# A change to a kernel

A Trainium2 kernel in raw Bass. Each change is traced through the code before it is run; then its result is given, and at the end why.

## The inputs

From the reference program:

~~~python
D_MODEL = 1024
BATCH = 1
SEQ = 256
DEPTH = 2
CHUNK = 64
N_EVEN = (DEPTH + 1) // 2
N_ODD = DEPTH // 2
D_POOL = D_MODEL // 2
N_POOL_GROUPS = 4
POOL_WINDOWS = (2, 4, 8, 16)
D_POOL_GROUP = D_POOL // N_POOL_GROUPS
D_CONV = D_MODEL - D_POOL
CONV_WIDTH = 31
D_EVEN_IN = D_POOL + 2 * D_CONV
HEAD_DIM = 64
D_ATTN = D_MODEL // 2
N_ATTN_HEADS = D_ATTN // HEAD_DIM
D_SC = D_MODEL - D_ATTN
SC_WIDTH = 3
Q_BLOCK = 128
D_ODD_IN = 3 * D_ATTN + N_ATTN_HEADS + 3 * D_SC
D_FF = 2816
N_EXPERTS = 8
TOP_K = 2
D_EXPERT = 3584
NORM_EPS = 1e-6
kernel_name = "hybrid_pool_conformer_fox_shortconv_moe"
_drawn_inputs = setup_inputs
def setup_inputs(seed: int = 0) -> dict:
    key = jax.random.key(seed)
    ks = iter(jax.random.split(key, 32))
    def nrm(shape, scale):
        return jax.random.normal(next(ks), shape, jnp.float32) * scale
    def gain(shape):
        return 1.0 + nrm(shape, 0.05)
    E, O = N_EVEN, N_ODD
    head_offsets = jnp.linspace(1.0, 4.0, N_ATTN_HEADS, dtype=jnp.float32)
    return {
        "x": nrm((BATCH, SEQ, D_MODEL), 1.0),
        "ev_norm_mix": gain((E, D_MODEL)),
        "ev_w_in": nrm((E, D_MODEL, D_EVEN_IN), D_MODEL ** -0.5),
        "pool_w": nrm((E, N_POOL_GROUPS, D_POOL_GROUP, D_POOL_GROUP), D_POOL_GROUP ** -0.5),
        "pool_scale": gain((E, D_POOL)),
        "conv_dw_w": nrm((E, CONV_WIDTH, D_CONV), CONV_WIDTH ** -0.5),
        "conv_dw_b": nrm((E, D_CONV), 0.02),
        "conv_ln_g": gain((E, D_CONV)),
        "conv_ln_b": nrm((E, D_CONV), 0.02),
        "ev_w_out": nrm((E, D_POOL + D_CONV, D_MODEL), (D_POOL + D_CONV) ** -0.5),
        "ev_norm_ffn": gain((E, D_MODEL)),
        "ffn_w_gate": nrm((E, D_MODEL, D_FF), D_MODEL ** -0.5),
        "ffn_w_up": nrm((E, D_MODEL, D_FF), D_MODEL ** -0.5),
        "ffn_w_down": nrm((E, D_FF, D_MODEL), D_FF ** -0.5),
        "od_norm_mix": gain((O, D_MODEL)),
        "od_w_in": nrm((O, D_MODEL, D_ODD_IN), D_MODEL ** -0.5),
        "forget_bias": head_offsets[None, :] + nrm((O, N_ATTN_HEADS), 0.1),
        "q_norm_g": gain((O, HEAD_DIM)),
        "k_norm_g": gain((O, HEAD_DIM)),
        "sc_conv_w": nrm((O, SC_WIDTH, D_SC), SC_WIDTH ** -0.5),
        "od_w_out": nrm((O, D_ATTN + D_SC, D_MODEL), (D_ATTN + D_SC) ** -0.5),
        "od_norm_ffn": gain((O, D_MODEL)),
        "router_w": nrm((O, D_MODEL, N_EXPERTS), D_MODEL ** -0.5),
        "router_b": nrm((O, N_EXPERTS), 0.01),
        "moe_w_gate": nrm((O, N_EXPERTS, D_MODEL, D_EXPERT), D_MODEL ** -0.5),
        "moe_w_up": nrm((O, N_EXPERTS, D_MODEL, D_EXPERT), D_MODEL ** -0.5),
        "moe_w_down": nrm((O, N_EXPERTS, D_EXPERT, D_MODEL), D_EXPERT ** -0.5),
    }
def setup_inputs(seed=0):
    import zlib
    import numpy as np
    out = dict(_drawn_inputs(seed))
    spreads = {}
    factors = {'conv_ln_b': 3.723, 'q_norm_g': 4.146, 'k_norm_g': 4.582, 'router_b': 3.09}
    for name, (base, spread) in spreads.items():
        noise = np.random.default_rng([zlib.crc32(name.encode()), seed]).standard_normal(out[name].shape)
        drawn = base * np.exp(spread * noise) if base else spread * noise
        out[name] = __import__('jax').numpy.asarray(drawn.astype(out[name].dtype))
    for name, factor in factors.items():
        out[name] = (out[name] * factor).astype(out[name].dtype)
    return out
~~~

## The kernel

This version passes the check below. Parts that the changes do not touch are left out, as marked.

~~~python
from contextlib import ExitStack
import concourse.bass as bass
from concourse import mybir
F32 = mybir.dt.float32
F32R = mybir.dt.float32r
I32 = mybir.dt.int32
ALU = mybir.AluOpType
ACT = mybir.ActivationFunctionType
AX = mybir.AxisListType
P = 128
UNIT = 2048
RING = 14
HALF = UNIT // 2
SPLITS = 4
AHEAD = 3
EPS = 1e-6
WINDOWS = (2, 4, 8, 16)
NEG = -1.0e30
def build_trunk(nc, a, out):
    T, D = a["x"].shape[1:]
    TT, DT = T // P, D // P
    C = a["pool_scale"].shape[1]
    CT = C // P
    TAPS = a["conv_dw_w"].shape[1]
    STAPS = a["sc_conv_w"].shape[1]
    F = a["ffn_w_gate"].shape[2]
    NH = a["forget_bias"].shape[1]
    HD = a["q_norm_g"].shape[1]
    NE = a["router_w"].shape[2]
    FE = a["moe_w_gate"].shape[3]
    PADC, PADS, PADP = TAPS - 1, STAPS - 1, max(WINDOWS) - 1
    FB = F // 256
    EB = FE // 512
    def cols_unit(w, c0):
        return w[:, c0:c0 + 256].rearrange("(k p) n -> p k n", p=P), DT, 256
    def half_unit(w, k0, c0):
        return w[k0 * P:(k0 + 4) * P, c0:c0 + 512].rearrange("(k p) n -> p k n", p=P), 4, 512
    def rows_unit(w, k0):
        return w[k0 * P:(k0 + 2) * P, :].rearrange("(k p) n -> p k n", p=P), 2, D
# ... lines 40 to 42 left out
    E_IN = 0
    E_OUT = len(units)
    units += [rows_unit(a["ev_w_out"][0], 2 * m) for m in range(DT // 2)]
    FFN = len(units)
# ... lines 47 to 56 left out
    O_IN = len(units)
# ... lines 58 to 61 left out
    O_Q, O_K, O_V, O_SX, O_SC, O_SB = O_IN, O_IN + 2, O_IN + 4, O_IN + 6, O_IN + 8, O_IN + 10
    O_OUT = len(units)
    units += [rows_unit(a["od_w_out"][0], 2 * m) for m in range(DT // 2)]
    MOE = len(units)
# ... lines 66 to 78 left out
    with ExitStack() as ctx:
        def sb(name, shape, dt=F32):
            return ctx.enter_context(nc.sbuf_tensor(name, shape, dt))
        def sem(name):
            return ctx.enter_context(nc.semaphore(name))
        FR = 64 + NH
        HR = 32 + 2 * NH
# ... lines 86 to 90 left out
        xhi = sb("xhi", [P, DT, T], F32R)
        xlo = sb("xlo", [P, DT, T], F32R)
        hhi = sb("hhi", [P, 2, 512], F32R)
        hlo = sb("hlo", [P, 2, 512], F32R)
        ohi = hhi[:, :, :].rearrange("p a (b t) -> p (a b) t", t=T)
        olo = hlo[:, :, :].rearrange("p a (b t) -> p (a b) t", t=T)
        wfhi = hlo[:, :, :].rearrange("p a b -> p (a b)")[:, 0:DT * FR].rearrange("p (k r) -> p k r", r=FR)
        wflo = sb("wflo", [P, DT, FR], F32R)
        heads = hhi[0:HR, :, :].rearrange("p a b -> p (a b)")
        split_rows = sb("split_rows", [P, 2, T], F32R)
        fsum = split_rows[0:FR, 0, :]
        fneg = split_rows[0:FR, 1, :]
        dispT = split_rows[:, 0, :].rearrange("p (t s) -> p t s", t=TT)
        rqT = hlo[0:HR, :, :].rearrange("p a b -> p (a b)")[:, DT * FR:DT * FR + T]
        yhi, ylo = (x[:, :, P:T].rearrange("p (h c) n -> p h c n", h=2) for x in (xhi, xlo))
        ARENA = 6152
        arena = sb("arena", [P, ARENA])
        class Phase:
            def __init__(self):
                self.at = 0
            def take(self, *dims):
                n = 1
                for x in dims:
                    n *= x
                flat = arena[:, self.at:self.at + n]
                self.at += n
                assert self.at <= ARENA
                if len(dims) == 1:
                    return flat
                if len(dims) == 2:
                    return flat.rearrange("p (a b) -> p a b", a=dims[0])
                return flat.rearrange("p (a b c) -> p a b c", a=dims[0], b=dims[1])
        even = Phase()
        upad = even.take(CT, PADC + T)
        cacc = even.take(CT, T)
# ... lines 126 to 150 left out
        act = hrT[:, 0:4, :].rearrange("p (a b) t -> p a (b t)", a=2)
        ehid = hrT[:, 4:8, :].rearrange("p (a b) t -> p a (b t)", a=2)
        lg = moe.take(TT, 12, NE)
        ss = sb("ss", [P, 4, TT])
        rstd = sb("rstd", [P, 4, TT])
        vrow = cacc[:, 0, 0:P]
        drow = cacc[:, 1, 0:P]
        vcol = sb("vcol", [P, P])
        dcol = sb("dcol", [P, P])
        ident = sb("ident", [P, P])
        ones = sb("ones", [P, T])
        headmean = sb("headmean", [P, P // HD])
        lnmean = sb("lnmean", [P, P])
        before = sb("before", [P, P])
        identw = sb("identw", [P, 3 * P], F32R)
        causal = sb("causal", [P, 3 * P], F32R)
        pick = sb("pick", [FR, NH], F32R)
        eps = sb("eps", [P, 1])
        iota = sb("iota", [P, T])
# ... lines 170 to 183 left out
        bank = [ctx.enter_context(nc.psum_tensor(f"bank{i}", [P, 512], F32)) for i in range(8)]
# ... lines 185 to 203 left out
        xhi_ready = sem("xhi_ready")
        xlo_ready = sem("xlo_ready")
        sig_ready = sem("sig_ready")
        u_ready = sem("u_ready")
        xpad_ready = sem("xpad_ready")
        pool_step = sem("pool_step")
        pooled_ready = sem("pooled_ready")
        poolmix_done = sem("poolmix_done")
        conv_step = sem("conv_step")
        conv_ready = sem("conv_ready")
        mean_done = sem("mean_done")
        xc_ready = sem("xc_ready")
        csq_ready = sem("csq_ready")
        cvar_done = sem("cvar_done")
        crms_ready = sem("crms_ready")
        crstd_ready = sem("crstd_ready")
        cn_ready = sem("cn_ready")
        cout_ready = sem("cout_ready")
        resid_ready = sem("resid_ready")
# ... lines 223 to 292 left out
        SCW = n
        NV = n + STAPS * CT
        ND = TAPS * CT
        def col(name, k):
            i = rows[name][0] + k
            return vcol[:, i:i + 1]
        norms = ("ev_norm_mix", "ev_norm_ffn", "od_norm_mix")
        VECTORS, SMALL = 16 * (len(rows) + 2), 16 * (8 + FR // NH)
        def view(u, k):
            return ring[:, u % RING, :].rearrange("p (k n) -> p k n", k=k)
        def half_shape(u):
            k = (units[u] if u < MOE else (None, (4 if expert_units[(u - MOE) % PER][2] is not None else 2)))[1]
            return (DT, P) if k == DT else (k // 2, UNIT // k)
        def raw_half(u, h):
            k, n_ = half_shape(u)
            if k == DT:
                return view(u, DT)[:, :, h * P:(h + 1) * P]
            return ring[:, u % RING, h * HALF:(h + 1) * HALF].rearrange("p (k n) -> p k n", k=k)
        def split_half(part, u, h):
            return part[:, (2 * u + h) % SPLITS, :].rearrange("p (k n) -> p k n", k=half_shape(u)[0])
        SHORT_BANKS = (7, 0, 1, 7)
        LOADS_PER = 16 * (PER // RING)
        ROUTER_STEPS = 2 + 2 * TT + 1
        def split_hi(eng, x, i=None):
            u, h = x // 2, x % 2
            if h == 0:
                eng.wait_ge(loaded[u % RING], 16 * (u // RING + 1) + (0 if i is None else i * LOADS_PER))
            if x >= SPLITS:
                eng.wait_ge(half_done, x - SPLITS + 1 + (0 if i is None else i * 2 * PER))
            eng.activation(split_half(whi, u, h), raw_half(u, h), ACT.Copy).then_inc(hi_ready, 1)
        def split_lo(eng, x, i=None):
            u, h = x // 2, x % 2
            eng.wait_ge(hi_ready, x + 1 + (0 if i is None else i * 2 * PER))
            eng.tensor_tensor(split_half(wlo, u, h), raw_half(u, h), split_half(whi, u, h).bitcast(F32),
                              ALU.subtract).then_inc(lo_ready, 1)
        def run(eng, expert):
            with eng.Fori(0, NE - 1) as i:
                expert(i, False)
            eng.wait_ge(over_ready, 1)
            more = eng.value_load(over[0:1, 0:1], min_val=0, max_val=1)
            with eng.If(more == 1):
                with eng.Fori(NE - 1, 2 * NE - 1) as i:
                    expert(i, False)
                expert(2 * NE - 1, True)
            with eng.Else():
                expert(NE - 1, True)
# ... lines 339 to 360 left out
            def load_expert(i, e, j):
                name, k0, c0 = expert_units[j]
                u = MOE + j
                if c0 is None:
                    src = a[name][0][e, k0 * P:(k0 + 2) * P, :].rearrange("(k p) n -> p k n", p=P)
                else:
                    src = a[name][0][e, k0 * P:(k0 + 4) * P, c0:c0 + 512].rearrange("(k p) n -> p k n", p=P)
                sp.wait_ge(lo_ready, i * (2 * PER) + 2 * (u - RING + 1))
                sp.dma_start(view(u, 2 if c0 is None else 4), src).then_inc(loaded[u % RING], 16)
# ... lines 370 to 382 left out
        def _(pool):
            n = [0]
            def chain(ins):
                n[0] += 1
                ins.then_inc(pool_const, 1)
                pool.wait_ge(pool_const, n[0])
# ... lines 389 to 416 left out
            m = [0]
            def step(ins):
                m[0] += 1
                ins.then_inc(pool_step, 1)
                pool.wait_ge(pool_step, m[0])
            L = PADP + T
            pool.wait_ge(u_ready, 2)
            pool.wait_ge(xpad_ready, 2)
            step(pool.tensor_tensor(winA[:, :, 1:L], xpad[:, :, 1:L], xpad[:, :, 0:L - 1], ALU.add))
# ... lines 426 to 429 left out
            for g in range(CT):
                w = (winA if g % 2 == 0 else winB)[:, g, PADP:L]
                step(pool.tensor_tensor(w, w, rcount[:, g, :], ALU.mult))
                pool.tensor_tensor(w, w, xpad[:, g, PADP:L], ALU.subtract).then_inc(pooled_ready, 1)
                pool.wait_ge(pooled_ready, g + 1)
            pool.wait_ge(half_done, 2 * O_IN)
            pool.memset(wfhi.bitcast(F32), 0.0).then_inc(wide_ready, 1)
            pool.memset(wflo[:, :, :].bitcast(F32), 0.0).then_inc(wide_ready, 1)
            chain(pool.memset(heads.bitcast(F32), 0.0))
            for k, r in enumerate((0, 32)):
# ... lines 440 to 443 left out
        def _(s):
            cursor = [0]
            def splits_to(n_):
                while cursor[0] < n_:
                    split_hi(s, cursor[0])
                    cursor[0] += 1
            def after_half(n_):
                splits_to(n_ + AHEAD)
                s.wait_ge(half_done, n_)
            def squares(k):
                for t in range(TT):
                    if k:
                        s.wait_ge(resid_ready, 4 * (k - 1) + 2 * t + 2)
                    s.activation(normed[:, t, :], resid[:, t, :], ACT.Square, accum_out=ss[:, k, t:t + 1]).then_inc(sq_done, 1)
                s.wait_ge(sq_done, TT * (k + 1))
                s.activation(ss[:, k, :], ss[:, k, :], ACT.Sqrt, bias=eps[:, 0:1], scale=1.0 / D).then_inc(rms_ready, 1)
            def gain(k):
                for d in range(DT):
                    if d % 2 == 0:
                        s.wait_ge(turned, 4 * k + d // 2 + 1)
                    s.activation(xhi[:, d, :], bank[d // 2][:, (d % 2) * T:(d % 2 + 1) * T], ACT.Copy,
                                 scale=col(norms[k], d)).then_inc(xhi_ready, 1)
            s.wait_ge(pool_const, 1)
            s.wait_ge(x_loaded, 16)
            squares(0)
            splits_to(SPLITS)
            s.wait_ge(vec_ready, 2)
            gain(0)
            for j in range(2):
                after_half(2 * (E_IN + 2 * j + 2))
                s.activation(sig[:, j, :], bank[5 + 2 * j][:, :], ACT.Sigmoid).then_inc(sig_ready, 1)
            s.wait_ge(consts, 6)
            for j in range(2):
                after_half(2 * (E_IN + 5 + j))
                s.activation(xpad[:, 2 * j:2 * j + 2, PADP:], bank[j][:, :].rearrange("p (c t) -> p c t", c=2),
                             ACT.Copy).then_inc(xpad_ready, 1)
            splits_to(2 * E_OUT + SPLITS)
            for g in range(CT):
                s.wait_ge(poolmix_done, g // 2 + 1)
                s.activation(xhi[:, g, :], bank[2 + g // 2][:, (g % 2) * T:(g % 2 + 1) * T], ACT.Copy,
                             scale=col("pool_scale", g)).then_inc(xhi_ready, 1)
            splits_to(2 * E_OUT + 2 * SPLITS)
            for j in range(CT):
                s.wait_ge(xc_ready, j + 1)
                s.activation(csq[:, j, :], cacc[:, j, :], ACT.Square).then_inc(csq_ready, 1)
            s.wait_ge(cvar_done, 1)
            s.activation(crms[:, 0, :], bank[5][:, 0:T], ACT.Sqrt, bias=eps[:, 0:1]).then_inc(crms_ready, 1)
            for j in range(CT):
                s.wait_ge(cn_ready, j + 1)
                s.activation(csq[:, j, :], cacc[:, j, :], ACT.Silu, bias=col("conv_ln_b", j),
                             scale=col("conv_ln_g", j)).then_inc(cout_ready, 1)
                s.wait_ge(cout_ready, j + 1)
                s.activation(xhi[:, CT + j, :], csq[:, j, :], ACT.Copy).then_inc(xhi_ready, 1)
            XE = 2 * DT
            squares(1)
            splits_to(2 * FFN + SPLITS)
            gain(1)
            for j in range(FB):
                after_half(2 * (ffn_gate[j] + 1))
                if j >= 2:
                    s.wait_ge(hid_ready, j - 1)
                s.activation(gated[:, j % 2, :], bank[4 + j % 2][:, :], ACT.Silu).then_inc(silu_ready, 1)
                splits_to(2 * (ffn_up[j] + 1) + AHEAD)
                s.wait_ge(hid_ready, j + 1)
                if j >= 2:
                    s.wait_ge(half_done, 2 * (ffn_down[j - 2] + 1))
                s.activation(hhi[:, j % 2, :], hidden[:, j % 2, :], ACT.Copy).then_inc(hhi_ready, 1)
            splits_to(2 * O_IN)
            squares(2)
# ... lines 513 to 515 left out
            for r in (0, 64):
                s.activation(wfhi[:, :, r:r + NH], wf[:, :, :], ACT.Copy).then_inc(wf_hi, 1)
            gain(2)
            s.wait_ge(f_step, 2)
            s.activation(fl[0:FR, 2, :], fl[0:FR, 1, :], ACT.Exp, scale=-1.0).then_inc(f_act, 1)
            s.wait_ge(f_act, 1)
            s.activation(fl[0:FR, 3, :], fl[0:FR, 2, :], ACT.Ln, bias=1.0).then_inc(f_act, 1)
# ... lines 523 to 529 left out
            s.wait_ge(rq_turned, 1)
            s.activation(rqT, bank[3][0:HR, 0:T], ACT.Copy).then_inc(rqhi_ready, 1)
            after_half(2 * (O_V + 2))
            for t in range(TT):
                s.activation(v[:, t, :], bank[t][:, :], ACT.Copy).then_inc(v_ready, 1)
            for j in range(2):
                after_half(2 * (O_SX + j + 1))
                s.wait_ge(qk_ready, j + 1)
                s.activation(sxs[:, 2 * j:2 * j + 2, :], bank[j][:, :].rearrange("p (c t) -> p c t", c=2),
                             ACT.Copy).then_inc(sx_copied, 1)
            def attention_hi(i):
                h, q = i // 2, i % 2
                r = (h % 2) * HD
                s.wait_ge(o_done, i + 1)
                s.activation(ohi[r:r + HD, h // 2, q * P:(q + 1) * P], bank[2 + i % 2][r:r + HD, 0:P],
                             ACT.Copy).then_inc(o_hi, 1)
            def short_part(j):
                s.wait_ge(short_ready, j + 1)
                s.activation(xhi[:, CT + j, :], sacc[:, j, :], ACT.Copy).then_inc(short_hi, 1)
            for i in range(2 * NH + 2):
                if i < 2 * NH:
# ... lines 551 to 571 left out
            def gathered_hi(k):
                for h in range(2):
                    s.wait_ge(gathered, 2 * k + h + 1)
                    s.activation(xhi[:, 4 * h:4 * h + 4, 0:P], bank[(7, 1)[h]][:, :].rearrange("p (c t) -> p c t", c=4),
                                 ACT.Copy).then_inc(ehi_ready, 1)
            gathered_hi(0)
            def expert(i, last):
                mine = [2 * MOE + AHEAD]
                def more(n_):
                    while mine[0] < min(2 * MOE + n_, 2 * (MOE + PER) + (0 if last else AHEAD)):
                        split_hi(s, mine[0], i)
                        mine[0] += 1
                def after(n_):
                    more(n_ + AHEAD)
                    s.wait_ge(half_done, i * (2 * PER) + 2 * MOE + n_)
# ... lines 587 to 600 left out
                for h in range(2):
                    s.activation(yhi[:, h, :, :], bank[4 + h][:, :].rearrange("p (c n) -> p c n", c=4), ACT.Copy,
                                 scale=gslot[:, 0:1]).then_inc(yhi_ready, 1)
            run(s, expert)
        @block.tensor
        def _(pe):
            def product(dst, lhs, rhs, start, stop):
                pe.matmul(dst, lhs[0], rhs[0], start=start, stop=False)
                pe.matmul(dst, lhs[0], rhs[1], start=False, stop=False)
                return pe.matmul(dst, lhs[1], rhs[0], start=False, stop=stop)
            def halves(u, i=None):
                for h in range(2):
                    x = 2 * u + h
                    pe.wait_ge(lo_ready, x + 1 + (0 if i is None else i * 2 * PER))
                    yield h, split_half(whi, u, h), split_half(wlo, u, h)
            def cols_half(u, c, wh, wl, b, tiles_before=None):
                for k in range(DT):
                    if tiles_before is not None:
                        pe.wait_ge(xlo_ready, tiles_before + k + 1)
                    mm = product(bank[b][:, c * T:(c + 1) * T], (wh[:, k, :], wl[:, k, :]),
                                 (xhi[:, k, :], xlo[:, k, :]), k == 0, k == DT - 1)
                mm.then_inc(half_done, 1)
            def cols_product(u, b, tiles_before=None):
                for c, wh, wl in halves(u):
                    cols_half(u, c, wh, wl, b, tiles_before if c == 0 else None)
            def rows_product(u, lhs, first, last):
                for k, wh, wl in halves(u):
                    for t in range(TT):
                        for h in range(2):
                            cols = slice(h * 512, (h + 1) * 512)
                            mm = product(bank[2 * t + h][:, :], lhs(k, t), (wh[:, 0, cols], wl[:, 0, cols]),
                                         first and k == 0, last and k == 1)
                            if last and k == 1 and (t, h) != (TT - 1, 1):
                                mm.then_inc(sum_done, 1)
                    mm.then_inc(half_done, 1)
            def turn(k):
                for b in range(4):
                    for c in range(2):
                        for t in range(TT):
                            d = 2 * b + c
                            if d == 0:
                                pe.wait_ge(normed_ready, TT * (k if k < 3 else 4) + t + 1)
                            mm = pe.transpose(bank[b][:, c * T + t * P:c * T + (t + 1) * P],
                                              normed[:, t, d * P:(d + 1) * P], ident[:, :])
                    mm.then_inc(turned, 1)
            def out_product(u0, ms, tiles_before=None, source=(xhi, xlo)):
                for m in ms:
                    if tiles_before is not None:
                        pe.wait_ge(xlo_ready, tiles_before + 2 * m + 2)
                    rows_product(u0 + m, lambda k, t: tuple(x[:, 2 * m + k, t * P:(t + 1) * P] for x in source),
                                 m == 0, m == DT // 2 - 1)
            pe.wait_ge(pool_const, 3)
            pe.wait_ge(vectors_loaded, VECTORS)
            pe.transpose(bank[7][:, 0:NV], vrow[0:NV, :], ident[0:NV, 0:NV]).then_inc(vec_turned, 1)
            pe.transpose(bank[6][:, 0:ND], drow[0:ND, :], ident[0:ND, 0:ND]).then_inc(vec_turned, 1)
            turn(0)
            pe.wait_ge(vec_ready, 2)
            for m, b in enumerate((4, 5, 6, 7, 0, 1)):
                cols_product(E_IN + m, b, 0 if m == 0 else None)
            pe.wait_ge(small_loaded, SMALL)
            for g in range(CT):
                pe.wait_ge(pooled_ready, g + 1)
                w = (winA if g % 2 == 0 else winB)[:, g, PADP:]
                mm = pe.matmul(bank[2 + g // 2][:, (g % 2) * T:(g % 2 + 1) * T], poolw[:, g, :], w, start=True, stop=True)
                if g % 2:
                    mm.then_inc(poolmix_done, 1)
            pe.wait_ge(xlo_ready, DT + CT)
            out_product(E_OUT, range(CT // 2))
            pe.wait_ge(conv_ready, 4)
            for j in range(CT):
                mm = pe.matmul(bank[4][:, 0:T], lnmean[:, :], cacc[:, j, :], start=(j == 0), stop=(j == CT - 1))
            mm.then_inc(mean_done, 1)
            for j in range(CT):
                pe.wait_ge(csq_ready, j + 1)
                mm = pe.matmul(bank[5][:, 0:T], lnmean[:, :], csq[:, j, :], start=(j == 0), stop=(j == CT - 1))
            mm.then_inc(cvar_done, 1)
            out_product(E_OUT, range(CT // 2, DT // 2), DT)
            pe.wait_ge(resid_ready, 4)
            turn(1)
            for j in range(FB + 1):
                if j < FB:
                    if j >= 2:
                        pe.wait_ge(hid_ready, j - 1)
                    cols_product(ffn_gate[j], 4 + j % 2, 2 * DT if j == 0 else None)
                    cols_product(ffn_up[j], 6 + j % 2)
                if j >= 1:
# ... lines 687 to 699 left out
            def v_half(u, h, wh, wl):
                for k in range(2):
                    for t in range(TT):
                        kk = 4 * u + 2 * h + k
                        mm = product(bank[t][:, :], tuple(x[:, kk, t * P:(t + 1) * P] for x in (xhi, xlo)),
                                     (wh[:, k, :], wl[:, k, :]), kk == 0, kk == DT - 1)
                mm.then_inc(half_done, 1)
# ... lines 707 to 724 left out
            def spread_rq(m):
                if m >= 2:
                    pe.wait_ge(qk_ready, m - 1)
                for c in range(2):
                    mm = pe.matmul(bank[2 + m % 2][:, c * T:(c + 1) * T], heads[:, (2 * m + c) * P:(2 * m + c + 1) * P], rqT,
                                   start=True, stop=True)
                mm.then_inc(spread, 1)
# ... lines 732 to 755 left out
            def turn_probs(i):
                nk = (i % 2 + 1) * P
                pe.wait_ge(p_ready, i + 1)
                if i >= 1:
                    pe.wait_ge(pT_ready, i)
                for c in range(nk // P):
                    mm = pe.transpose(bank[6][:, c * P:(c + 1) * P], probs[:, i % 2, c * P:(c + 1) * P], ident[:, :])
                mm.then_inc(pT_done, 1)
            def attend(i):
                h, q = i // 2, i % 2
                r = (h % 2) * HD
                pe.wait_ge(pT_ready, i + 1)
                if i >= 2:
                    pe.wait_ge(o_lo, i - 1)
                for c in range(q + 1):
                    mm = pe.matmul(bank[2 + i % 2][r:r + HD, 0:P], v[:, c, h * HD:(h + 1) * HD],
                                   probsT[:, i % 2, c * P:(c + 1) * P], start=(c == 0), stop=(c == q))
                mm.then_inc(o_done, 1)
# ... lines 774 to 807 left out
            def gather(k):
                pe.wait_ge(disp_ready, 2 * k + 2)
                for h in range(2):
                    for c in range(4):
                        for t in range(TT):
                            d = 4 * h + c
                            mm = pe.matmul(bank[(7, 1)[h]][:, c * P:(c + 1) * P], normed[:, t, d * P:(d + 1) * P],
                                           disp[:, t, :], start=(t == 0), stop=(t == TT - 1))
                    mm.then_inc(gathered, 1)
# ... lines 817 to 820 left out
                def up_product(j, b):
                    for g in range(2):
                        for h, wh, wl in halves(MOE + j + g, i):
                            for k in range(2):
                                kk = 4 * g + 2 * h + k
                                mm = product(bank[b][:, :], (xhi[:, kk, 0:P], xlo[:, kk, 0:P]),
                                             (wh[:, k, :], wl[:, k, :]), kk == 0, kk == DT - 1)
                            mm.then_inc(half_done, 1)
# ... lines 829 to 879 left out
        def _(d):
            cursor = [0]
            def splits_to(n_):
                while cursor[0] < n_:
                    split_lo(d, cursor[0])
                    cursor[0] += 1
            def after_half(n_):
                splits_to(n_ + AHEAD)
                d.wait_ge(half_done, n_)
            for g, w in enumerate(WINDOWS):
                if g == 0:
                    d.wait_ge(pool_const, 4)
                d.tensor_scalar(rcount[:, g, :], iota[:, :], 1.0, float(w), ALU.add, ALU.min).then_inc(dve_const, 1)
            for g in range(CT):
                d.wait_ge(dve_const, g + 1)
                d.reciprocal(rcount[:, g, :], rcount[:, g, :]).then_inc(dve_const, 1)
            d.wait_ge(vec_turned, 2)
            d.tensor_copy(vcol[:, 0:NV], bank[7][:, 0:NV]).then_inc(vec_ready, 1)
            d.tensor_copy(dcol[:, 0:ND], bank[6][:, 0:ND]).then_inc(vec_ready, 1)
            def normalize(k):
                d.wait_ge(rms_ready, k + 1)
                d.reciprocal(rstd[:, k, :], ss[:, k, :]).then_inc(rstd_ready, 1)
                d.wait_ge(rstd_ready, k + 1)
                for t in range(TT):
                    d.tensor_scalar(normed[:, t, :], resid[:, t, :], rstd[:, k, t:t + 1], None, ALU.mult).then_inc(normed_ready, 1)
            def scaled_lo(dst, src, scale, hi):
                return d.scalar_tensor_tensor(out=dst, in0=src, scalar=scale, in1=hi.bitcast(F32), op0=ALU.mult,
                                              op1=ALU.subtract)
            def gain(k):
                for n_ in range(DT):
                    if n_ % 2 == 0:
                        d.wait_ge(xhi_ready, DT * (k if k == 0 else k + 1) + n_ + 2)
                    scaled_lo(xlo[:, n_, :], bank[n_ // 2][:, (n_ % 2) * T:(n_ % 2 + 1) * T], col(norms[k], n_),
                              xhi[:, n_, :]).then_inc(xlo_ready, 1)
            sums = [0]
            def residual(u):
                splits_to(2 * u)
                for t in range(TT):
                    for h in range(2):
                        if (t, h) != (TT - 1, 1):
                            sums[0] += 1
                            d.wait_ge(sum_done, sums[0])
                        else:
                            d.wait_ge(half_done, 2 * u)
                        r = resid[:, t, h * 512:(h + 1) * 512]
                        d.tensor_tensor(r, r, bank[2 * t + h][:, :], ALU.add).then_inc(resid_ready, 1)
            d.wait_ge(x_loaded, 16)
            normalize(0)
            splits_to(SPLITS)
            d.wait_ge(vec_ready, 2)
            gain(0)
            d.wait_ge(consts, 1)
            for j in range(2):
                splits_to(2 * (E_IN + 2 * j + 2) + AHEAD)
                d.wait_ge(sig_ready, j + 1)
                d.tensor_tensor(upad[:, 2 * j:2 * j + 2, PADC:], bank[4 + 2 * j][:, :].rearrange("p (c t) -> p c t", c=2),
                                sig[:, j, :].rearrange("p (c t) -> p c t", c=2), ALU.mult).then_inc(u_ready, 1)
            splits_to(2 * E_OUT)
            for s_ in range(TAPS):
                if s_ == 8:
                    splits_to(2 * E_OUT + SPLITS)
                if s_ == 20:
                    for g in range(CT):
                        d.wait_ge(xhi_ready, DT + (g // 2) * 2 + 2)
                        scaled_lo(xlo[:, g, :], bank[2 + g // 2][:, (g % 2) * T:(g % 2 + 1) * T], col("pool_scale", g),
                                  xhi[:, g, :]).then_inc(xlo_ready, 1)
                for j in range(CT):
                    w = dcol[:, s_ * CT + j:s_ * CT + j + 1]
                    src = upad[:, j, s_:s_ + T]
                    if s_ == 0:
                        d.wait_ge(u_ready, j // 2 + 1)
                        ins = d.tensor_scalar(cacc[:, j, :], src, w, col("conv_dw_b", j), ALU.mult, ALU.add)
                    else:
                        d.wait_ge(conv_step, (s_ - 1) * CT + j + 1)
                        ins = d.scalar_tensor_tensor(out=cacc[:, j, :], in0=src, scalar=w, in1=cacc[:, j, :],
                                                     op0=ALU.mult, op1=ALU.add)
                    ins.then_inc(conv_ready if s_ == TAPS - 1 else conv_step, 1)
            splits_to(2 * E_OUT + 2 * SPLITS)
            d.wait_ge(mean_done, 1)
            for j in range(CT):
                d.wait_ge(conv_ready, j + 1)
                d.tensor_tensor(cacc[:, j, :], cacc[:, j, :], bank[4][:, 0:T], ALU.subtract).then_inc(xc_ready, 1)
            d.wait_ge(crms_ready, 1)
            d.reciprocal(crms[:, 1, :], crms[:, 0, :]).then_inc(crstd_ready, 1)
            d.wait_ge(crstd_ready, 1)
            for j in range(CT):
                d.wait_ge(xc_ready, j + 1)
                d.wait_ge(csq_ready, j + 1)
                d.tensor_tensor(cacc[:, j, :], cacc[:, j, :], crms[:, 1, :], ALU.mult).then_inc(cn_ready, 1)
            for j in range(CT):
                d.wait_ge(xhi_ready, DT + CT + j + 1)
                d.tensor_tensor(xlo[:, CT + j, :], csq[:, j, :], xhi[:, CT + j, :].bitcast(F32), ALU.subtract).then_inc(xlo_ready, 1)
            residual(FFN)
            normalize(1)
            splits_to(2 * FFN + SPLITS)
            gain(1)
            for j in range(FB):
                splits_to(2 * (ffn_gate[j] + 1) + AHEAD)
                after_half(2 * (ffn_up[j] + 1))
                d.wait_ge(silu_ready, j + 1)
                if j >= 2:
                    d.wait_ge(hhi_ready, j - 1)
                d.tensor_tensor(hidden[:, j % 2, :], gated[:, j % 2, :], bank[6 + j % 2][:, :], ALU.mult).then_inc(hid_ready, 1)
                if j >= 2:
                    d.wait_ge(half_done, 2 * (ffn_down[j - 2] + 1))
                d.wait_ge(hhi_ready, j + 1)
                d.tensor_tensor(hlo[:, j % 2, :], hidden[:, j % 2, :], hhi[:, j % 2, :].bitcast(F32),
                                ALU.subtract).then_inc(hlo_ready, 1)
            residual(O_IN)
            normalize(2)
# ... lines 990 to 992 left out
            for k, r in enumerate((0, 64)):
                d.wait_ge(wf_hi, k + 1)
                d.tensor_tensor(wflo[:, :, r:r + NH], wf[:, :, :], wfhi[:, :, r:r + NH].bitcast(F32),
                                ALU.subtract).then_inc(wf_lo, 1)
            gain(2)
            z, az, lse, F_ = (fl[0:FR, k, :] for k in (0, 1, 3, 1))
            d.wait_ge(f_done, 1)
            d.wait_ge(small_loaded, SMALL)
            d.tensor_scalar(z, bank[2][0:FR, 0:T], fb[:, 0:1], None, ALU.add).then_inc(f_step, 1)
            d.wait_ge(f_step, 1)
            d.scalar_tensor_tensor(out=az, in0=z, scalar=-1.0, in1=z, op0=ALU.mult, op1=ALU.max).then_inc(f_step, 1)
            d.wait_ge(f_act, 2)
            d.scalar_tensor_tensor(out=z, in0=z, scalar=0.0, in1=lse, op0=ALU.min, op1=ALU.subtract).then_inc(f_step, 1)
            d.wait_ge(f_step, 3)
            d.tensor_tensor_scan(F_, ones[0:FR, :], z, 0.0, ALU.mult, ALU.add).then_inc(f_ready, 1)
            d.wait_ge(f_ready, 1)
            d.tensor_copy(fsum, F_).then_inc(f_ready, 1)
            d.wait_ge(f_ready, 2)
            d.tensor_tensor(fsum[64:FR, :], F_[64:FR, :], fsum[64:FR, :].bitcast(F32), ALU.subtract).then_inc(f_ready, 1)
            d.wait_ge(f_ready, 3)
            d.tensor_scalar(fneg, fsum.bitcast(F32), -1.0, None, ALU.mult).then_inc(f_ready, 1)
            d.tensor_scalar(qkg[:, 0:1], qkg[:, 0:1], float(HD) ** -0.5, None, ALU.mult).then_inc(f_ready, 1)
            splits_to(2 * (O_V + 1) + AHEAD)
            d.wait_ge(qrms_ready, 1)
# ... lines 1017 to 1019 left out
            d.wait_ge(rqhi_ready, 1)
            d.tensor_tensor(rqT[32:HR, :], bank[3][32:HR, 0:T], rqT[32:HR, :].bitcast(F32), ALU.subtract).then_inc(rqlo_ready, 1)
            splits_to(2 * (O_V + 2) + AHEAD)
            d.wait_ge(f_ready, 5)
            for m in range(4):
# ... lines 1025 to 1029 left out
                d.scalar_tensor_tensor(out=qkT[:, m, :, :].rearrange("p c t -> p (c t)"), in0=bank[4 + m][:, :],
                                       scalar=qkg[:, m // 2:m // 2 + 1], in1=qsq[:, m, :], op0=ALU.mult,
                                       op1=ALU.mult).then_inc(qk_ready, 1)
            splits_to(2 * (O_SX + 2) + AHEAD)
            d.memset(spad[:, :, 0:PADS], 0.0).then_inc(z_ready, 1)
            def short_in(j):
                d.wait_ge(half_done, 2 * (O_SC + j + 1))
                d.wait_ge(sx_copied, j + 1)
                d.tensor_tensor(spad[:, 2 * j:2 * j + 2, PADS:],
                                bank[SHORT_BANKS[j]][:, :].rearrange("p (c t) -> p c t", c=2),
                                sxs[:, 2 * j:2 * j + 2, :], ALU.mult).then_inc(z_ready, 1)
            short = [(s_, 2 * g + j) for g in range(2) for s_ in range(STAPS) for j in range(2)]
            def short_count(s_, j):
                return short.index((s_, j)) + 1
            def short_tap(s_, j):
                w = vcol[:, SCW + s_ * CT + j:SCW + s_ * CT + j + 1]
                src = spad[:, j, s_:s_ + T]
                if s_ == 0:
                    d.wait_ge(z_ready, j // 2 + 2)
                    ins = d.tensor_scalar(sacc[:, j, :], src, w, None, ALU.mult)
                else:
                    d.wait_ge(s_step, short_count(s_ - 1, j))
                    ins = d.scalar_tensor_tensor(out=sacc[:, j, :], in0=src, scalar=w, in1=sacc[:, j, :],
                                                 op0=ALU.mult, op1=ALU.add)
                ins.then_inc(s_step, 1)
            def short_gate(j):
                d.wait_ge(half_done, 2 * (O_SB + j // 2 + 1))
                d.wait_ge(s_step, short_count(STAPS - 1, j))
                d.tensor_tensor(sacc[:, j, :], sacc[:, j, :],
                                bank[SHORT_BANKS[2 + j // 2]][:, (j % 2) * T:(j % 2 + 1) * T],
                                ALU.mult).then_inc(short_ready, 1)
            def short_rest(j):
                d.wait_ge(short_hi, j + 1)
                d.tensor_tensor(xlo[:, CT + j, :], sacc[:, j, :], xhi[:, CT + j, :].bitcast(F32),
                                ALU.subtract).then_inc(short_lo, 1)
            def softmax_max(i):
                nk = (i % 2 + 1) * P
                d.wait_ge(score_done, i + 1)
                d.tensor_reduce(rmax[:, i, 0:1], bank[4 + i % 2][:, 0:nk], AX.X, ALU.max).then_inc(max_step, 1)
                d.wait_ge(max_step, i + 1)
                d.tensor_scalar(rmax[:, i, 1:2], rmax[:, i, 0:1], -1.0, None, ALU.mult).then_inc(max_ready, 1)
            def softmax_norm(i):
                nk = (i % 2 + 1) * P
                d.wait_ge(exp_ready, i + 1)
                d.reciprocal(rmax[:, i, 3:4], rmax[:, i, 2:3]).then_inc(p_step, 1)
                d.wait_ge(p_step, i + 1)
                d.tensor_scalar(probs[:, i % 2, 0:nk], probs[:, i % 2, 0:nk], rmax[:, i, 3:4], None,
                                ALU.mult).then_inc(p_ready, 1)
            def copy_pT(i):
                nk = (i % 2 + 1) * P
                d.wait_ge(pT_done, i + 1)
                d.tensor_copy(probsT[:, i % 2, 0:nk], bank[6][:, 0:nk]).then_inc(pT_ready, 1)
            def attention_lo(i):
                h, q = i // 2, i % 2
                r = (h % 2) * HD
                d.wait_ge(o_hi, i + 1)
                d.tensor_tensor(olo[r:r + HD, h // 2, q * P:(q + 1) * P], bank[2 + i % 2][r:r + HD, 0:P],
                                ohi[r:r + HD, h // 2, q * P:(q + 1) * P].bitcast(F32), ALU.subtract).then_inc(o_lo, 1)
# ... lines 1088 to 1119 left out
            def chain(ins):
                r[0] += 1
                ins.then_inc(r_step, 1)
                d.wait_ge(r_step, r[0])
# ... lines 1124 to 1155 left out
            def dispatch(k):
                for t in range(TT):
                    d.tensor_scalar(disp[:, t, :], iota[:, 0:P], pos[:, t, bass.ds(k, 1)], None,
                                    ALU.is_equal).then_inc(disp_ready, 1)
            def gathered_lo(k):
                for h in range(2):
                    d.wait_ge(ehi_ready, 2 * k + h + 1)
                    d.tensor_tensor(xlo[:, 4 * h:4 * h + 4, 0:P], bank[(7, 1)[h]][:, :].rearrange("p (c t) -> p c t", c=4),
                                    xhi[:, 4 * h:4 * h + 4, 0:P].bitcast(F32), ALU.subtract).then_inc(elo_ready, 1)
# ... lines 1165 to 1174 left out
                def more(n_):
                    while mine[0] < min(2 * MOE + n_, 2 * (MOE + PER) + (0 if last else AHEAD)):
                        split_lo(d, mine[0], i)
                        mine[0] += 1
                def after(n_):
                    more(n_ + AHEAD)
                    d.wait_ge(half_done, i * (2 * PER) + 2 * MOE + n_)
# ... lines 1182 to 1215 left out
def kernel(**inputs):
# ... lines 1217 to 1222 left out
    for name, value in inputs.items():
        value = np.ascontiguousarray(value)
        arrays[f"in_{name}"] = value
        args[name] = nc.dram_tensor(f"in_{name}", value.shape, mybir.dt.from_np(value.dtype), kind="ExternalInput").ap()
    shape = inputs["x"].shape
    result = nc.dram_tensor("out_x", shape, F32, kind="ExternalOutput").ap()
# ... lines 1229 to 1232 left out
~~~

## The check

Each version is built for the chip and then run in the instruction-level simulator with its race detector on. The run must end, and the outputs must be finite and agree with the reference within bounds. A version can fail by a data race, a semaphore race, a deadlock, NaN or inf, wrong values, a read of memory that it has not written, or a refusal by the build. The simulator fills memory that was never written with NaN and refuses most reads of bytes that still belong to an earlier tile.

## Change 1, to the kernel above

~~~diff
--- before.py
+++ after.py
@@ -103,6 +103,14 @@
         dispT = split_rows[:, 0, :].rearrange("p (t s) -> p t s", t=TT)
         rqT = hlo[0:HR, :, :].rearrange("p a b -> p (a b)")[:, DT * FR:DT * FR + T]
         yhi, ylo = (x[:, :, P:T].rearrange("p (h c) n -> p h c n", h=2) for x in (xhi, xlo))
+        PTAPS, DIAGS = 13, 8
+        VTAPS = TAPS - PTAPS
+        UW = T + PTAPS - 1
+        diag_hi, diag_lo = (x[:, :, :].rearrange("p a b -> p (a b)").rearrange("p (g n) -> p g n", n=P) for x in (hhi, hlo))
+        def u_part(lo, j):
+            if j < 3:
+                return (xlo if lo else xhi)[:, CT:, :].rearrange("p c t -> p (c t)")[:, j * UW:(j + 1) * UW]
+            return wflo[:, :, :].rearrange("p k r -> p (k r)")[:, lo * UW:(lo + 1) * UW]
         ARENA = 6152
         arena = sb("arena", [P, ARENA])
         class Phase:
@@ -157,6 +165,8 @@
         drow = cacc[:, 1, 0:P]
         vcol = sb("vcol", [P, P])
         dcol = sb("dcol", [P, P])
+        dround = sb("dround", [P, TAPS * CT], F32R)
+        drest = sb("drest", [P, TAPS * CT])
         ident = sb("ident", [P, P])
         ones = sb("ones", [P, T])
         headmean = sb("headmean", [P, P // HD])
@@ -210,6 +220,12 @@
         pooled_ready = sem("pooled_ready")
         poolmix_done = sem("poolmix_done")
         conv_step = sem("conv_step")
+        dround_ready = sem("dround_ready")
+        drest_ready = sem("drest_ready")
+        diag_ready = sem("diag_ready")
+        tap_done = sem("tap_done")
+        uhi_ready = sem("uhi_ready")
+        ulo_ready = sem("ulo_ready")
         conv_ready = sem("conv_ready")
         mean_done = sem("mean_done")
         xc_ready = sem("xc_ready")
@@ -469,32 +485,48 @@
             splits_to(SPLITS)
             s.wait_ge(vec_ready, 2)
             gain(0)
+            s.activation(dround[:, :], dcol[:, 0:ND], ACT.Copy).then_inc(dround_ready, 1)
+            def diagonals(n0, n1):
+                for n_ in range(n0, n1):
+                    i = (VTAPS + n_ % PTAPS) * CT + n_ // PTAPS
+                    if n_ >= DIAGS:
+                        s.wait_ge(tap_done, n_ - DIAGS + 1)
+                    s.activation(diag_hi[:, n_ % DIAGS, :], ident[:, :], ACT.Copy, scale=dcol[:, i:i + 1]).then_inc(diag_ready, 1)
+                    s.activation(diag_lo[:, n_ % DIAGS, :], ident[:, :], ACT.Copy, scale=drest[:, i:i + 1]).then_inc(diag_ready, 1)
+            s.wait_ge(drest_ready, 1)
             for j in range(2):
                 after_half(2 * (E_IN + 2 * j + 2))
                 s.activation(sig[:, j, :], bank[5 + 2 * j][:, :], ACT.Sigmoid).then_inc(sig_ready, 1)
+                diagonals(j * (DIAGS // 2), (j + 1) * (DIAGS // 2))
             s.wait_ge(consts, 6)
             for j in range(2):
                 after_half(2 * (E_IN + 5 + j))
+                if j == 1:
+                    s.wait_ge(u_ready, 2)
+                    for c in range(CT):
+                        s.activation(u_part(0, c), upad[:, c, VTAPS:], ACT.Copy).then_inc(uhi_ready, 1)
                 s.activation(xpad[:, 2 * j:2 * j + 2, PADP:], bank[j][:, :].rearrange("p (c t) -> p c t", c=2),
                              ACT.Copy).then_inc(xpad_ready, 1)
             splits_to(2 * E_OUT + SPLITS)
+            diagonals(DIAGS, CT * PTAPS)
             for g in range(CT):
                 s.wait_ge(poolmix_done, g // 2 + 1)
                 s.activation(xhi[:, g, :], bank[2 + g // 2][:, (g % 2) * T:(g % 2 + 1) * T], ACT.Copy,
                              scale=col("pool_scale", g)).then_inc(xhi_ready, 1)
-            splits_to(2 * E_OUT + 2 * SPLITS)
             for j in range(CT):
                 s.wait_ge(xc_ready, j + 1)
                 s.activation(csq[:, j, :], cacc[:, j, :], ACT.Square).then_inc(csq_ready, 1)
+            splits_to(2 * E_OUT + SPLITS + 2)
             s.wait_ge(cvar_done, 1)
             s.activation(crms[:, 0, :], bank[5][:, 0:T], ACT.Sqrt, bias=eps[:, 0:1]).then_inc(crms_ready, 1)
+            splits_to(2 * E_OUT + SPLITS + 3)
             for j in range(CT):
                 s.wait_ge(cn_ready, j + 1)
                 s.activation(csq[:, j, :], cacc[:, j, :], ACT.Silu, bias=col("conv_ln_b", j),
                              scale=col("conv_ln_g", j)).then_inc(cout_ready, 1)
                 s.wait_ge(cout_ready, j + 1)
                 s.activation(xhi[:, CT + j, :], csq[:, j, :], ACT.Copy).then_inc(xhi_ready, 1)
-            XE = 2 * DT
+            splits_to(2 * FFN)
             squares(1)
             splits_to(2 * FFN + SPLITS)
             gain(1)
@@ -657,6 +689,15 @@
             pe.wait_ge(vec_ready, 2)
             for m, b in enumerate((4, 5, 6, 7, 0, 1)):
                 cols_product(E_IN + m, b, 0 if m == 0 else None)
+            for j in range(CT):
+                pe.wait_ge(ulo_ready, j + 1)
+                for t in range(PTAPS):
+                    n_ = j * PTAPS + t
+                    pe.wait_ge(diag_ready, 2 * n_ + 2)
+                    product(bank[6 + j // 2][:, (j % 2) * T:(j % 2 + 1) * T],
+                            (diag_hi[:, n_ % DIAGS, :], diag_lo[:, n_ % DIAGS, :]),
+                            (u_part(0, j)[:, t:t + T], u_part(1, j)[:, t:t + T]),
+                            t == 0, t == PTAPS - 1).then_inc(tap_done, 1)
             pe.wait_ge(small_loaded, SMALL)
             for g in range(CT):
                 pe.wait_ge(pooled_ready, g + 1)
@@ -664,16 +705,17 @@
                 mm = pe.matmul(bank[2 + g // 2][:, (g % 2) * T:(g % 2 + 1) * T], poolw[:, g, :], w, start=True, stop=True)
                 if g % 2:
                     mm.then_inc(poolmix_done, 1)
-            pe.wait_ge(xlo_ready, DT + CT)
-            out_product(E_OUT, range(CT // 2))
-            pe.wait_ge(conv_ready, 4)
             for j in range(CT):
+                pe.wait_ge(conv_ready, j // 2 + 1)
                 mm = pe.matmul(bank[4][:, 0:T], lnmean[:, :], cacc[:, j, :], start=(j == 0), stop=(j == CT - 1))
             mm.then_inc(mean_done, 1)
+            pe.wait_ge(xlo_ready, DT + CT)
+            out_product(E_OUT, range(1))
             for j in range(CT):
                 pe.wait_ge(csq_ready, j + 1)
                 mm = pe.matmul(bank[5][:, 0:T], lnmean[:, :], csq[:, j, :], start=(j == 0), stop=(j == CT - 1))
             mm.then_inc(cvar_done, 1)
+            out_product(E_OUT, range(1, CT // 2))
             out_product(E_OUT, range(CT // 2, DT // 2), DT)
             pe.wait_ge(resid_ready, 4)
             turn(1)
@@ -928,39 +970,58 @@
             splits_to(SPLITS)
             d.wait_ge(vec_ready, 2)
             gain(0)
+            d.wait_ge(dround_ready, 1)
+            d.tensor_tensor(drest[:, :], dcol[:, 0:ND], dround[:, :].bitcast(F32), ALU.subtract).then_inc(drest_ready, 1)
+            def tap(s_, j):
+                w = dcol[:, s_ * CT + j:s_ * CT + j + 1]
+                src = upad[:, j, s_:s_ + T]
+                if s_ == 0:
+                    ins = d.tensor_scalar(cacc[:, j, :], src, w, col("conv_dw_b", j), ALU.mult, ALU.add)
+                else:
+                    d.wait_ge(conv_step, (j // 2) * 2 * VTAPS + (s_ - 1) * 2 + j % 2 + 1)
+                    ins = d.scalar_tensor_tensor(out=cacc[:, j, :], in0=src, scalar=w, in1=cacc[:, j, :],
+                                                 op0=ALU.mult, op1=ALU.add)
+                ins.then_inc(conv_step, 1)
             d.wait_ge(consts, 1)
             for j in range(2):
                 splits_to(2 * (E_IN + 2 * j + 2) + AHEAD)
                 d.wait_ge(sig_ready, j + 1)
                 d.tensor_tensor(upad[:, 2 * j:2 * j + 2, PADC:], bank[4 + 2 * j][:, :].rearrange("p (c t) -> p c t", c=2),
                                 sig[:, j, :].rearrange("p (c t) -> p c t", c=2), ALU.mult).then_inc(u_ready, 1)
+                d.wait_ge(u_ready, j + 1)
+                for s_ in range(8 * j, VTAPS if j else 8):
+                    tap(s_, 0)
+                    tap(s_, 1)
+                    if s_ % 2 and cursor[0] < 2 * E_OUT:
+                        splits_to(cursor[0] + 1)
             splits_to(2 * E_OUT)
-            for s_ in range(TAPS):
-                if s_ == 8:
-                    splits_to(2 * E_OUT + SPLITS)
-                if s_ == 20:
-                    for g in range(CT):
-                        d.wait_ge(xhi_ready, DT + (g // 2) * 2 + 2)
-                        scaled_lo(xlo[:, g, :], bank[2 + g // 2][:, (g % 2) * T:(g % 2 + 1) * T], col("pool_scale", g),
-                                  xhi[:, g, :]).then_inc(xlo_ready, 1)
-                for j in range(CT):
-                    w = dcol[:, s_ * CT + j:s_ * CT + j + 1]
-                    src = upad[:, j, s_:s_ + T]
-                    if s_ == 0:
-                        d.wait_ge(u_ready, j // 2 + 1)
-                        ins = d.tensor_scalar(cacc[:, j, :], src, w, col("conv_dw_b", j), ALU.mult, ALU.add)
-                    else:
-                        d.wait_ge(conv_step, (s_ - 1) * CT + j + 1)
-                        ins = d.scalar_tensor_tensor(out=cacc[:, j, :], in0=src, scalar=w, in1=cacc[:, j, :],
-                                                     op0=ALU.mult, op1=ALU.add)
-                    ins.then_inc(conv_ready if s_ == TAPS - 1 else conv_step, 1)
-            splits_to(2 * E_OUT + 2 * SPLITS)
+            for j in range(CT):
+                d.wait_ge(uhi_ready, j + 1)
+                d.tensor_tensor(u_part(1, j), upad[:, j, VTAPS:], u_part(0, j).bitcast(F32), ALU.subtract).then_inc(ulo_ready, 1)
+            for s_ in range(VTAPS):
+                tap(s_, 2)
+                tap(s_, 3)
+                if s_ % 4 == 3:
+                    splits_to(cursor[0] + 1)
+            def add_taps(g):
+                d.wait_ge(tap_done, (2 * g + 2) * PTAPS)
+                d.wait_ge(conv_step, (g + 1) * 2 * VTAPS)
+                r = cacc[:, 2 * g:2 * g + 2, :]
+                d.tensor_tensor(r, r, bank[6 + g][:, :].rearrange("p (c t) -> p c t", c=2), ALU.add).then_inc(conv_ready, 1)
+            add_taps(0)
+            add_taps(1)
+            for g in range(CT):
+                d.wait_ge(xhi_ready, DT + (g // 2) * 2 + 2)
+                scaled_lo(xlo[:, g, :], bank[2 + g // 2][:, (g % 2) * T:(g % 2 + 1) * T], col("pool_scale", g),
+                          xhi[:, g, :]).then_inc(xlo_ready, 1)
             d.wait_ge(mean_done, 1)
             for j in range(CT):
-                d.wait_ge(conv_ready, j + 1)
+                d.wait_ge(conv_ready, j // 2 + 1)
                 d.tensor_tensor(cacc[:, j, :], cacc[:, j, :], bank[4][:, 0:T], ALU.subtract).then_inc(xc_ready, 1)
+            splits_to(2 * E_OUT + SPLITS + 2)
             d.wait_ge(crms_ready, 1)
             d.reciprocal(crms[:, 1, :], crms[:, 0, :]).then_inc(crstd_ready, 1)
+            splits_to(2 * E_OUT + SPLITS + 3)
             d.wait_ge(crstd_ready, 1)
             for j in range(CT):
                 d.wait_ge(xc_ready, j + 1)
@@ -969,6 +1030,7 @@
             for j in range(CT):
                 d.wait_ge(xhi_ready, DT + CT + j + 1)
                 d.tensor_tensor(xlo[:, CT + j, :], csq[:, j, :], xhi[:, CT + j, :].bitcast(F32), ALU.subtract).then_inc(xlo_ready, 1)
+            splits_to(2 * FFN)
             residual(FFN)
             normalize(1)
             splits_to(2 * FFN + SPLITS)
~~~

### Trace

1. Hunks in order.
   - Views: PTAPS=13, VTAPS=18, UW=268. `diag_hi`/`diag_lo` lie over hhi/hlo. `u_part` lies over xhi/xlo tiles 4 to 7 (j<3) and over wflo (j=3).
   - Buffers: `dround` (F32R) and `drest`, 124 columns each.
   - Six semaphores: dround_ready, drest_ready, diag_ready, tap_done, uhi_ready, ulo_ready.
   - Scalar engine: rounds the taps, builds diagonals, writes the high parts of u, moves the splits.
   - Tensor engine: 52 tap products into banks 6 and 7. The mean moves before `out_product`, which is cut in two around the variance.
   - Vector engine: taps 0 to 17 stay, then low parts and `add_taps`. conv_ready now ends at 2 instead of 4.

2. Shapes. upad has 30+256=286 columns, so `upad[:, c, VTAPS:]` is 268 wide, equal to UW. Three parts take 804 of the 1024 columns in tiles 4 to 7. FR=72 gives wflo 576 columns, and two parts take 536. The last window is t=12, columns 12 to 267, inside. hhi holds 1024 columns, which is 8 slots of 128. The shapes close.

3. Space. The additions are 2 x 496 = 992 bytes. The visible large tensors already sum high: ring 114688, xhi and xlo 16384, arena 24608, hhi and hlo 8192. Lines 86 to 90 and 170 to 183 are left out, so the total cannot be formed. This stays a small residual.

4. Tap coefficients. `dround` reads dcol on the scalar engine after `s.wait_ge(vec_ready, 2)`. `drest` waits dround_ready and the diagonals wait drest_ready. DVE reaches drest after gain(0), which needs only xhi_ready from ACT's gain, issued earlier; no cycle. Index for n_=0: (18+0)*4+0=72; n_=20: (18+7)*4+1=101; n_=51: (18+12)*4+3=123, the last column of ND=124. Each is tap s, channel tile j, as in `s_ * CT + j`. ident is covered: vec_ready follows vec_turned, which follows the PE's `pool_const` wait of 3 and its use of ident. Rounding ident*dcol into F32R gives the same value as dround, so drest is the matching rest.

5. Does writing u_part destroy a live operand? High parts follow `after_half(2 * (E_IN + 5 + j))` with j=1, that is half_done 12 if E_OUT is 6 (lines 40 to 42 are left out, but the six products give 12 halves). All E_IN reads of xhi and xlo are then complete. Low parts wait uhi_ready, so the same order carries to xlo. wflo is first touched elsewhere by the pool memset after `half_done, 2 * O_IN`. Closed. upad itself is complete at u_ready 2, and its zero columns precede that by DVE's consts wait.

6. Later overwrite of tiles 4 to 7: ACT writes `xhi[:, CT + j, :]` after cn_ready, which follows add_taps and so tap_done 52. xlo is written by DVE after the same. The Trainium skill's page "TensorE: Matmul & The Clock Gate" states that matmuls complete in program order, so 52 covers every read. hhi and hlo in the FFN come later still.

7. Diagonal ring. n_=0 to 7 need no wait. n_=8 waits tap_done 1, and n_=51 waits 44, which is product 43 on slot 3; 51%8=3. The PE waits diag_ready 2n+2, with two ACT increments each: 2, 42 at n_=20, 104. Both sides agree.

8. Tap products. j=0,1 go to bank 6, j=2,3 to bank 7. `t == 0` starts each group. Starting j=1 clears the bits of the whole bank, but the page "PSUM — Partial Sum Buffer" says only bits are cleared, not data, and j=0 is complete. Earlier readers: bank 6 by DVE for u and bank 7 by ACT for sig; ulo_ready follows both. `add_taps(0)` reads bank 6 after tap_done 26 while the PE writes bank 7. No same-bank overlap.

9. conv_step. First pair: tap(s,0) waits (s-1)*2+1 and tap(s,1) waits (s-1)*2+2, exactly the position of the previous tap. s=17: 33 and 34. Pair total 36. Second pair s=1: 37 and 38; end 72. add_taps waits 36 and 72. All increments are on one engine. Same-engine read-after-write is therefore waited on.

10. Could the splits deadlock? ACT: 7, 11, 13, 15, then 16 before `diagonals(DIAGS, ...)`; x=15 waits half_done 12. DVE: 7, then 8 to 11 in the first taps, 12 at s_=9, and 13 to 16 at s_=3, 7, 11, 15. The PE finishes E_IN with lo 12 before any tap product. While ACT waits on tap_done, DVE already has hi up to 16. No cycle.

11. After the taps: the PE does poolmix, then mean with conv_ready 1 for j=0,1 and 2 for j=2,3. DVE needs ACT's scaled tiles before xlo_ready 12; ACT reaches them after diagonals, with poolmix_done. DVE issues both add_taps before that, so the mean is not held by them. `out_product(E_OUT, range(1))` needs lo 14, present, and yields half_done 14. ACT issues csq before its splits to 18, and x=16,17 wait 13 and 14. Then cvar_done. Unit 7 uses lo 16 and gives half_done 16; x=18 and 19 wait 15 and 16. Unit 8 needs lo 18 and xlo_ready 14; unit 9 needs lo 20 and xlo_ready 16. DVE gives lo 18 before crms_ready, 19 before cn, and 20 by `splits_to(2 * FFN)`. No stall.

12. Banks across that order: product groups stay open in banks 0 to 3 while the variance uses bank 5, another bank, so bits are not cleared. Bank 4 is read for xc after mean_done. Banks 2 and 3 are free at xlo_ready 12. Banks 0 and 1 are free through xpad_ready and pooled_ready.

13. Does csq share arena bytes with pool buffers? Lines 126 to 150 are left out. xc_ready follows mean_done, which on the PE follows poolmix, so pool windows are dead even if shared. cacc is rewritten by xc only after mean_done.

14. Removed waits: conv_ready 4 has visible replacements at both readers. `XE` disappears; no printed line reads it, and left-out ACT lines cannot be judged. The new F32R operands (`diag_hi`, `diag_lo`, `u_part`) are all written through F32R views by ACT or DVE. The odd 4-byte window starts meet element alignment; the Trainium skill names no stricter rule for F32R.

15. Weighing: no fault was found on any schedule. The riskiest access is the reuse of xhi/xlo tiles 4 to 7 for u, closed before by half_done 12 and after by `d.wait_ge(tap_done, (2 * g + 2) * PTAPS)`. What remains is space and unseen lines. The forecast is a pass.

Verdict before the run: it passes the check (chance of passing: 84 in 100).

### Result

The version passed the check.

## Why change 1 passed

A near version deadlocked:

~~~text
DeadlockException: Deadlock detected!
simulate(): machine quiescent with 51 timeline(s) still parked — deadlock:
  core 0 I-1117: parked on SemWait { wait: SyncWait { sync_type: semaphore, id: 156, ant_name: Some("resid_ready"), wait_mode: sem_ge_imm, wait_value: Some(2), wait_reg: None }, receive_overhead_ns: 8 }
  core 0 I-112: parked on SemWait { wait: SyncWait { sync_type: semaphore, id: 115, ant_name: Some("lo_ready"), wait_mode: sem_ge_imm, wait_value: Some(20), wait_reg: None }, receive_overhead_ns: 0 }
[cut]
~~~

From that version to this one:

~~~diff
--- before.py
+++ after.py
@@ -527,5 +527,5 @@
                 s.wait_ge(cout_ready, j + 1)
                 s.activation(xhi[:, CT + j, :], csq[:, j, :], ACT.Copy).then_inc(xhi_ready, 1)
-            XE = 2 * DT
+            splits_to(2 * FFN)
             squares(1)
             splits_to(2 * FFN + SPLITS)
@@ -1031,4 +1031,5 @@
                 d.wait_ge(xhi_ready, DT + CT + j + 1)
                 d.tensor_tensor(xlo[:, CT + j, :], csq[:, j, :], xhi[:, CT + j, :].bitcast(F32), ALU.subtract).then_inc(xlo_ready, 1)
+            splits_to(2 * FFN)
             residual(FFN)
             normalize(1)
~~~

The easiest place to break was the last split before the second norm. Assume six E_IN units, as the tensor loop has; then E_OUT is 6, FFN is 10 and the last `ev_w_out` half is x=19. ACT's last earlier call, `splits_to(2 * E_OUT + SPLITS + 3)`, stops at 19 halves, x=0 to 18.

In the near version ACT then enters `squares(1)` and waits resid_ready 2, one of the printed parked waits. DVE's `residual(FFN)` begins with `splits_to(2 * u)`, whose x=19 needs hi_ready 20, which ACT has not reached; that wait is likely among the cut ones. The tensor engine needs lo_ready 20 for x=19; the other printed wait is for that count, though the message does not name the engine that is parked on it. `sum_done` comes only with that last half, so resid_ready cannot rise and the ring closes.

ACT's added `splits_to(2 * FFN)` before `squares(1)` breaks it: x=19 waits only half_done 16, which unit 7 supplies. DVE's own added call repeats what `residual(FFN)` does first, so by the code it is not what removes the cycle (not run alone).

The rule comes from the code and the message: an engine must issue the split its consumer needs before waiting on that consumer's result.

The trace in hindsight. The forecast was right. Step 11 decided it: it followed the splits to lo 20 and found no stall. Its split counts recount correctly (x=18 and 19 wait half_done 15 and 16), but it credited DVE's `splits_to(2 * FFN)` and did not name ACT's call before `squares(1)`, the line that matters. Step 15 put the main risk elsewhere, in the reuse of xhi and xlo.

Steps 3, 5, 13 and 14 touched left-out lines. The pass settles that the build finds space, that the removed `XE` is not missed, and that the check saw no race in the reused buffers; it settles nothing about the chip.

To carry over. When a change moves weight splits among an engine's other work, check that each engine has issued the last split of a product before it waits on anything derived from that product's sum.
